# A change to a kernel

A Trainium2 kernel in Tile. Each change is traced through the code before it is run; then its result is given, and at the end why.

## The inputs

From the reference program:

~~~python
D_MODEL = 1024
BATCH = 1
SEQ = 256
DEPTH = 2
N_MEM = 256
EPS = 1e-6
NEG_INF = -1e30
Q_BLOCK = 128
DIFF_HEADS = 8
DIFF_QK_DIM = 64
DIFF_V_DIM = 2 * DIFF_QK_DIM
DIFF_QK_WIDTH = 2 * DIFF_HEADS * DIFF_QK_DIM
DIFF_WIDTH = DIFF_HEADS * DIFF_V_DIM
DIL_GROUPS = ((128, 1), (512, 4), (2048, 16))
N_DIL_GROUPS = len(DIL_GROUPS)
DIL_HEADS = 4
DIL_HEAD_DIM = 128
DIL_WIDTH = DIL_HEADS * DIL_HEAD_DIM
DIL_QKV_WIDTH = N_DIL_GROUPS * DIL_WIDTH
MEM_HEADS = 4
MEM_HEAD_DIM = 128
MEM_WIDTH = MEM_HEADS * MEM_HEAD_DIM
N_BRANCH = 3
REL_BUCKETS = 32
REL_MAX_DIST = 1024
N_BIAS_HEADS = DIFF_HEADS + N_DIL_GROUPS * DIL_HEADS
IN_SIZES = (DIFF_QK_WIDTH, DIFF_QK_WIDTH, DIFF_WIDTH, DIFF_WIDTH,
            DIL_QKV_WIDTH, DIL_QKV_WIDTH, DIL_QKV_WIDTH, DIL_WIDTH,
            MEM_WIDTH, MEM_WIDTH, N_BRANCH * D_MODEL)
N_IN = sum(IN_SIZES)
DEPTH_2 = 4
N_MIXERS = 3
HEAD_DIM = 64
RMS_EPS = 1e-6
SWA_Q_HEADS = D_MODEL // HEAD_DIM
SWA_KV_HEADS = SWA_Q_HEADS // 4
def setup_inputs(seed=0):
    out = dict(first_inputs(seed))
    for name, value in second_inputs(seed + 1).items():
        if name != "x":
            out[name + "_2"] = value
    return out
def setup_inputs(seed=0):
    import zlib
    import numpy as np
    out = dict(_drawn_inputs(seed))
    spreads = {}
    factors = {'g_norm': 3.313,
     'g_mem': 8.0,
     'swa_sinks_2': 8.0,
     'gla_b_gate_2': 5.036,
     'gla_head_norm_2': 5.271}
    for name, (base, spread) in spreads.items():
        noise = np.random.default_rng([zlib.crc32(name.encode()), seed]).standard_normal(out[name].shape)
        drawn = base * np.exp(spread * noise) if base else spread * noise
        out[name] = __import__('jax').numpy.asarray(drawn.astype(out[name].dtype))
    for name, factor in factors.items():
        out[name] = (out[name] * factor).astype(out[name].dtype)
    return out
~~~

## The kernel

This version passes the check below. Parts that the changes do not touch are left out, as marked.

~~~python
import math
from contextlib import ExitStack
import numpy as np
import concourse.bass as bass
import concourse.tile as tile
from concourse import mybir
from concourse._compat import with_exitstack
F32 = mybir.dt.float32
F32R = mybir.dt.float32r
U8 = mybir.dt.uint8
I32 = mybir.dt.int32
AF = mybir.ActivationFunctionType
ALU = mybir.AluOpType
AX = mybir.AxisListType
PSUM = bass.MemoryType.PSUM
D = 1024
T = 256
NKT = 8
DEPTH = 2
DEPTH_2 = 4
D_FF = 2816
NFF = D_FF // 128
EPS = 1e-6
NEG = -1e30
BIG = 3e38
DIL_SCALE = 128 ** -0.5
LAM_INIT = [0.8 - 0.6 * math.exp(-0.3 * l) for l in range(DEPTH)]
LEVELS = (32, 16, 8, 4, 2, 1)
HP = 400
HPX = 400
HPW = 400
ARAW = 2
AGATE = 4
TL = 1
SPLITS = 2
SPS = 1
SPO = 1
ASPL = 1
R_HEAVY = 0.45
R_LIGHT = 1.4
R_FFN = 1.25
R_MIX = 0.0
R_DIFF = 0.2
NU0 = 2
LIM = 6
JX = 0
JM = 1
U2 = (1, 2, 2)
U2F = 2
POFF = 0
GDMA = 0
GU = (9,)
GO = 0
LAGS = (3, 3)
LAGF = 2
SB = 8
GKM = 4
GKF = 4
S_ADA = 2
PTL = 1
LIMF = 4
R_GLA = 0.0
R_FOX = 0.0
SUM_POOL = 1
GATE1 = 1
GATE2 = 1
GK = 3
NSQ = 5
RAW = 3
WB = 4
PTMS = 1
SKB = 1
RSW = 0
PERM = np.concatenate([np.arange(0, T, 2), np.arange(1, T, 2)])
TE, TO = 256, 512
PV_GNORM, PV_GMEM, PV_GFIN = 0, 16, 32
PV_GAIN, PV_FIN2, PV_HN, PV_ADAB = 40, 104, 112, 114
PV_N = PV_ADAB + 4 * 48
# ... lines 79 to 82 left out
    def r(a, n):
        return np.arange(a, a + n)
# ... lines 85 to 102 left out
U_DIFF, U_DIL, U_MQ, U_DG, U_LG, U_MG, U_GATE = 0, 12, 30, 32, 36, 38, 40
SWA_ORDER = [8 * m + 4 * e + j for m in range(2) for j in range(4) for e in range(2)]
class Kern:
    def __init__(self, ctx, tc, a):
        self.ctx, self.tc, self.nc, self.a = ctx, tc, tc.nc, a
        nc = self.nc
        self.const = ctx.enter_context(tc.tile_pool(name="const", bufs=1))
        self.slab = ctx.enter_context(tc.tile_pool(name="slab", bufs=1))
        self.act = ctx.enter_context(tc.tile_pool(name="act", bufs=1))
        self.hp = ctx.enter_context(tc.tile_pool(name="hp", bufs=2))
        self.psms = ctx.enter_context(tc.tile_pool(name="psms", bufs=1, space=PSUM))
        self.psum = ctx.enter_context(tc.tile_pool(name="psum", bufs=1, space=PSUM))
        self.ffn, self.nmain = False, 0
        self.ada = self.ada_stream()
        self.cact = None
# ... lines 118 to 128 left out
    def uid(self, s):
        self.nuid += 1
        return f"{s}{self.nuid}"
    def ctile(self, shape, name, dt=F32):
        return self.const.tile(shape, dt, tag=name, name=name)
    def load_consts(self):
        nc, a = self.nc, self.a
        nc.scalar.preload_act_table_set("natural_log_exp_and_others")
        self.xT = self.ctile([128, NKT, T], "xT")
        for k in range(0, NKT, 2):
            nc.sync.dma_start(self.xT[:, k:k + 2], a["xT"][:, k:k + 2])
        self.pv = self.ctile([128, PV_N], "pv")
        nc.scalar.dma_start(self.pv, a["pv"])
        self.eps = self.ctile([128, 1], "eps")
        nc.gpsimd.memset(self.eps, EPS)
        self.eps2 = self.ctile([128, 1], "eps2")
        nc.gpsimd.memset(self.eps2, EPS * EPS)
        self.ones = {}
        for n in (1024, 256):
            t = self.ctile([128, 128], f"ones{n}")
            nc.gpsimd.memset(t, 1.0 / n)
            self.ones[n] = t
        self.ident = self.ctile([128, 128], "ident")
        nc.scalar.dma_start(self.ident, a["ident"])
        self.onesr = self.ctile([128, 128], "onesr", F32R)
        nc.scalar.activation(self.onesr, self.ones[1024], AF.Copy, scale=8.0)
        self.sinks = self.ctile([128, 2 * 16], "sinks")
        nc.scalar.dma_start(self.sinks, bass.AP(a["sinks"].tensor, 0, [[0, 128], [1, 32]]))
        self.nsinks = self.ctile([128, 2 * 16], "nsinks")
        nc.vector.tensor_scalar(self.nsinks, self.sinks, -1.0, None, ALU.mult)
    def split(self, src, H, L):
        i1 = self.nc.scalar.copy(H, src)
        i2 = self.nc.vector.tensor_sub(L, src, H.bitcast(F32))
        return i1.ins, i2.ins
    def load_slab(self, dram):
        nc, tc = self.nc, self.tc
        gate = self.gates.pop(0) if self.gates else ()
        raw = self.slab.tile([128, 2048], F32, tag="raw", name=self.uid("raw"), bufs=RAW)
        with ExitStack() as ctx:
            if GDMA:
                for ins in gate:
                    ctx.enter_context(tc.issue_after(ins))
            nc.sync.dma_start(raw, dram)
        with ExitStack() as ctx:
            for ins in gate:
                ctx.enter_context(tc.issue_after(ins))
            parts = self.split_slab(raw)
        self.credit += self.rate
        while self.credit >= 1:
            self.credit -= 1
            with tc.issue_after(self.slab_ins[0][1]):
                next(self.ada, None)
        return parts
    def split_slab(self, raw):
        parts = []
        for i in range(2):
            H = self.slab.tile([128, 1024], F32R, tag="wh", name=self.uid("wh"), bufs=WB)
            L = self.slab.tile([128, 1024], F32R, tag="wl", name=self.uid("wl"), bufs=WB)
            for q in range(self.splits):
                n = 1024 // self.splits
                c = slice(q * n, (q + 1) * n)
                ins = self.split(raw[:, i * 1024 + q * n:i * 1024 + (q + 1) * n], H[:, c], L[:, c])
                self.slab_ins[i * self.splits + q] = ins
            parts.append((H, L))
        return parts
    def ada_stream(self):
        nc, a = self.nc, self.a
        def fetch(src):
            raw = self.slab.tile([128, D], F32, tag="adaraw", name=self.uid("araw"), bufs=ARAW)
            nc.sync.dma_start(raw, src)
            return raw
        def accumulate(raw, i, g):
            col = PV_ADAB + i * 48 + g
            m = self.modc[i][:, g:g + 1]
            for q in range(ASPL):
                c = slice(q * D // ASPL, (q + 1) * D // ASPL)
                nc.vector.tensor_tensor_reduce(
                    out=raw[:, c], in0=raw[:, c], in1=self.cact[:, c], scale=1.0,
                    scalar=m if q else self.pv[:, col:col + 1],
                    op0=ALU.mult, op1=ALU.add, accum_out=m)
            if g == 47:
                self.ada_done = i + 1
        self.cact = self.ctile([128, D], "cact")
        craw = fetch(bass.AP(a["c"].tensor, 0, [[0, 128], [1, D]]))
        nc.scalar.activation(self.cact, craw, AF.Exp, scale=-1.0)
# ... lines 214 to 218 left out
        for i in range(DEPTH_2):
            self.modc[i] = self.ctile([128, 48], f"modc{i}")
            for g in range(48):
                cur = (fetch(a["ada"][i, g]), i, g)
# ... lines 223 to 228 left out
    def finish_ada(self, i):
        while self.ada_done <= i:
            next(self.ada)
    def ps(self, tag, name):
        return self.psum.tile([128, 512], F32, tag=tag, name=self.uid(name), bufs={"m": 2, "a": 4, "o": 1}[tag])
    def ps_main(self):
        self.nmain += 1
        return self.ps("o" if self.ffn and self.nmain % 3 == 0 else "m", "pm")
    def ps_out(self):
        return self.ps("o", "po")
    def ps_att(self):
        return self.ps("a", "pa")
    def mm3(self, out, wH, wL, xH, xL, start, stop, wfirst=True):
        nc = self.nc
        for i, (w, x) in enumerate(((wH, xH), (wL, xH), (wH, xL))):
            l, r = (w, x) if wfirst else (x, w)
            nc.tensor.matmul(out, l, r, start=start and i == 0, stop=stop and i == 2,
                             skip_group_check=True)
    def unit(self, dram, h, form, nkt=NKT):
        hH, hL = h
        parts = self.load_slab(dram)
        ps = self.ps_main()
        for hf in range(nkt // 4):
            H, L = parts[hf]
            for n in range(2):
                for k4 in range(4):
                    kt = hf * 4 + k4
                    st = kt == 0 and n == 0
                    sp = kt == nkt - 1
                    if form == "T":
                        c0 = k4 * 256 + n * 128
                        self.mm3(ps[:, n * 256:(n + 1) * 256], H[:, c0:c0 + 128],
                                 L[:, c0:c0 + 128], hH[:, kt, :], hL[:, kt, :], st, sp)
                    else:
                        c0 = k4 * 256
                        self.mm3(ps[:, n * 256:(n + 1) * 256], H[:, c0:c0 + 256],
                                 L[:, c0:c0 + 256], hH[:, kt, n * 128:(n + 1) * 128],
                                 hL[:, kt, n * 128:(n + 1) * 128], st, sp, wfirst=False)
        return ps
    def small_proj(self, wt, ncol, h, out):
        hH, hL = h
        H = self.act.tile([128, NKT, ncol], F32R, tag="swh", name=self.uid("swh"))
        L = self.act.tile([128, NKT, ncol], F32R, tag="swl", name=self.uid("swl"))
        self.split(wt, H, L)
        for kt in range(NKT):
            for i, (w, x) in enumerate(((H, hH), (L, hH), (H, hL))):
                self.nc.tensor.matmul(out, w[:, kt, :], x[:, kt, :],
                                      start=kt == 0 and i == 0, stop=kt == NKT - 1 and i == 2)
    def rstd_from(self, ps, n, out, bias=None):
        nc = self.nc
        nc.scalar.activation(out, ps, AF.Ln, bias=self.eps)
        if bias is None:
            nc.scalar.activation(out, out, AF.Exp, scale=-0.5)
        else:
            nc.scalar.activation(out, out, AF.Exp, scale=-0.5, bias=bias)
    def norm_begin(self, ms=None):
        self.ms = ms if ms is not None else self.psms.tile([128, 512], F32, tag="ms", name=self.uid("ms"))
        self.ms_pend = []
    def norm_feed(self, x, k, n=1, pool=True, gain=None, col=0, raw=False, lim=LIM):
        nc = self.nc
        for i in range(k, k + n):
            if i >= self.sqz:
                v = self.z()[:, 0:T]
            else:
                v = self.work.tile([128, T], F32, tag="sq1", name=self.uid("sq"), bufs=self.nsq)
            xi = x[:, (i - k) * T:(i - k + 1) * T]
            if gain is None:
                nc.scalar.activation(v, xi, AF.Square)
            else:
                nc.scalar.activation(v, xi, AF.Square, scale=gain[:, i:i + 1])
            if not pool:
                nc.tensor.matmul(self.ms[:, 0:T], self.ones[1024], v, start=i == 0, stop=i == NKT - 1)
            elif raw:
                self.ms_pend.append((v, col, i == 0))
            elif i < lim:
                if i == 0:
                    if col:
                        ssum = self.z()[:, 0:T]
                    else:
                        ssum = self.work.tile([128, T], F32, tag="ssum", name=self.uid("ssum"), bufs=1)
                    (nc.gpsimd if SUM_POOL else nc.vector).tensor_copy(ssum, v)
                    self.ms_pend.append((ssum, col, len(self.ms_pend) == 0))
                else:
                    ssum = next(p[0] for p in self.ms_pend if p[1] == col)
                    (nc.gpsimd if SUM_POOL else nc.vector).tensor_tensor(ssum, ssum, v, ALU.add)
            else:
                self.ms_pend.append((v, col, False))
    def norm_mm(self):
        for i, (v, col, first) in enumerate(self.ms_pend):
            with self.tc.high_priority(offset=HP):
                self.nc.tensor.matmul(self.ms[:, col:col + T], self.ones[1024], v, start=first,
                                      stop=i == len(self.ms_pend) - 1, skip_group_check=True)
        self.ms_pend = []
    def norm_rstd(self):
        rstd = self.work.tile([128, T], F32, tag="rstd", name=self.uid("rstd"), bufs=1)
        self.rstd_from(self.ms[:, 0:T], T, rstd)
        return rstd
    def preload_ln(self, after):
        with self.tc.issue_after(after.ins):
            self.nc.scalar.preload_act_table_set("natural_log_exp_and_others")
    def hs_full(self):
        H = self.hp.tile([128, NKT, T + 2], F32R, tag="gH", name=self.uid("gH"))
        L = self.hp.tile([128, NKT, T], F32R, tag="gL", name=self.uid("gL"))
        return H, L
    def hs_pair(self):
        H, L = self.hs_full()
        return H[:, :, 0:T], L
    def u_begin(self, gain, shift=None):
        nc = self.nc
        H, L = self.hs_full()
        self.u, self.ugain, self.ushift = (H, L), gain, shift
        if shift is not None:
            nc.vector.tensor_copy(H[:, :, T], shift)
            nc.vector.tensor_sub(H[:, :, T + 1], shift, H[:, :, T].bitcast(F32))
    def u_feed(self, x, k, perm=False):
        nc = self.nc
        H, L = self.u[0][:, k, 0:T], self.u[1][:, k, :]
        if perm:
            x, H, L = self.eo(x), self.nat(H), self.nat(L)
        g = self.ugain[:, k:k + 1]
        i1 = nc.scalar.activation(H, x, AF.Identity, scale=g)
        i2 = nc.vector.scalar_tensor_tensor(L, x, g, H.bitcast(F32), ALU.mult, ALU.subtract)
        self.ulast = (i1.ins, i2.ins)
    def eo(self, x):
        return x.rearrange("p (c i) -> p c i", c=2)
    def nat(self, x):
        return x.rearrange("p (i c) -> p c i", c=2)
    def u_units(self, drams, hook):
        out = []
        for i, dram in enumerate(drams):
            out.append(self.u_unit(dram, [self.ps_att(), self.ps_att()], None if i else hook))
        self.u = None
        return out
    def u_unit(self, dram, banks, hook=None):
        parts = self.load_slab(dram)
        if hook:
            self.gates = [self.ulast if GATE1 else ()]
        uH, uL = self.u
        nu = T if self.ushift is None else T + 2
        for hf in range(2):
            H, L = parts[hf]
            for n in range(2):
                for k4 in range(4):
                    kt = hf * 4 + k4
                    c = slice(k4 * 256 + n * 128, k4 * 256 + n * 128 + 128)
                    for i, (w, x) in enumerate(((H, uH[:, kt, 0:nu]), (L, uH[:, kt, 0:nu]), (H, uL[:, kt, :]))):
                        self.nc.tensor.matmul(banks[n][:, 0:nu if i < 2 else T], w[:, c], x,
                                              start=kt == 0 and i == 0, stop=kt == NKT - 1 and i == 2,
                                              skip_group_check=True)
            if hf == 0 and hook:
                hook()
        return banks
    def u_bias(self, ps):
        b = self.work.tile([128, 1], F32, tag="ub", name=self.uid("ub"), bufs=4)
        self.nc.vector.tensor_scalar(b, ps[:, T:T + 1], ps[:, T + 1:T + 2], None, ALU.add)
        return b
    def u_evac(self, banks, out, rstd):
        nc = self.nc
        for n, ps in enumerate(banks):
            o = out[:, n * T:(n + 1) * T]
            nc.vector.tensor_mul(o, ps[:, 0:T], rstd)
            nc.scalar.activation(o, o, AF.Identity, bias=self.u_bias(ps))
    def norm_split(self, *args, **kw):
        with self.tc.high_priority(offset=HP):
            return self.norm_split_(*args, **kw)
    def norm_split_(self, x, gain, shift=None, out=None, rstd=None, gk=GK):
        nc = self.nc
        if rstd is None:
            rstd = self.norm_rstd()
        H, L = out or self.hs_pair()
        for k in range(NKT):
            t = self.work.tile([128, T], F32, tag="hn", name=self.uid("hn"), bufs=2)
            xk = x[k // 2][:, (k % 2) * T:(k % 2 + 1) * T] if isinstance(x, list) else x[:, k, :]
            nc.vector.scalar_tensor_tensor(t, xk, gain[:, k:k + 1], rstd, ALU.mult, ALU.mult)
            if shift is None:
                ins = self.split(t, H[:, k, :], L[:, k, :])
                if k == GK and GATE2 and self.gates:
                    self.gates.append(ins)
            else:
                s = shift[:, k:k + 1]
                i1 = nc.scalar.activation(H[:, k, :], t, AF.Identity, bias=s)
                i2 = nc.vector.scalar_tensor_tensor(L[:, k, :], t, s, H[:, k, :].bitcast(F32),
                                                    ALU.add, ALU.subtract)
                if k == gk and GATE2:
                    self.gates.append((i1.ins, i2.ins))
        return H, L
    def z(self, ps=None, tag="z", bufs=None, rev=0):
        t = self.zp.tile([128, 512], F32, tag=tag, name=self.uid(tag), bufs=bufs)
        if ps is not None:
            if rev:
                self.rev_copy(t[:, 0:rev], ps[:, 0:rev])
            if rev < 512:
                self.nc.scalar.copy(t[:, rev:], ps[:, rev:])
        return t
    def z_pair(self, src, rev=0, tags=("z", "mrg"), bufs=(None, 4)):
        H, L = [self.zp.tile([128, 512], F32R, tag=t, name=self.uid(t), bufs=b) for t, b in zip(tags, bufs)]
        if rev:
            self.split(self.blk(src[:, 0:rev]), self.rev(H[:, 0:rev]), self.rev(L[:, 0:rev]))
        if rev < 512:
            self.split(src[:, rev:], H[:, rev:], L[:, rev:])
        return H, L
    def pt_pair(self, ps, rev=False):
        H, L = [self.work.tile([128, 512], F32R, tag=t, name=self.uid(t), bufs=b) for t, b in (("pt", 2), ("ptl", PTL))]
        if rev:
            self.split(self.blk(ps), self.rev(H), self.rev(L))
        else:
            self.split(ps, H, L)
        return H, L
    def blk(self, x):
        return x.rearrange("p (b t) -> p b t", t=128)
    def rev(self, x):
        return self.blk(x)[:, :, ::-1]
    def rev_copy(self, out, src):
        self.nc.scalar.copy(self.rev(out), self.blk(src))
    def block1(self):
        nc, tc, a = self.nc, self.tc, self.a
        self.nsq, self.sqz = 2, NKT
        with ExitStack() as ctx:
            self.hs = ctx.enter_context(tc.tile_pool(name="hs1", bufs=1))
            self.zp = ctx.enter_context(tc.tile_pool(name="z1", bufs=10))
            self.work = ctx.enter_context(tc.tile_pool(name="wk1", bufs=2))
            for l in range(DEPTH):
                self.mixer(l)
    def lambdas(self):
        nc, a = self.nc, self.a
        lamp = self.z().rearrange("p (l i d) -> p l i d", l=DEPTH, i=4)
        nc.scalar.dma_start(
            lamp, bass.AP(a["lam"].tensor, 0, [[0, 128], [256, DEPTH], [64, 4], [1, 64]]))
        prod = self.z()[:, 0:256].rearrange("p (l i d) -> p l i d", l=DEPTH, i=2)
        for l in range(DEPTH):
            for i in range(2):
                nc.vector.tensor_mul(prod[:, l, i], lamp[:, l, 2 * i], lamp[:, l, 2 * i + 1])
        dots = self.ctile([128, DEPTH * 2], "lamdots")
        nc.vector.tensor_reduce(dots, prod.rearrange("p l i d -> p (l i) d"), AX.X, ALU.add)
        le = self.ctile([128, DEPTH, 2], "lamexp")
        nc.scalar.activation(le.rearrange("p l i -> p (l i)"), dots, AF.Exp)
        self.nlam = self.ctile([128, DEPTH], "nlam")
        for l in range(DEPTH):
            nc.vector.scalar_tensor_tensor(
                self.nlam[:, l:l + 1], le[:, l, 1:2], -LAM_INIT[l], le[:, l, 0:1],
                ALU.add, ALU.subtract)
        self.lnlam = []
        for l in range(DEPTH):
            t = self.ctile([128, 1], f"lnlam{l}")
            nc.gpsimd.memset(t, math.log(0.5 * (1.0 - LAM_INIT[l])))
            self.lnlam.append(t)
    def toeplitz(self):
        nc, a = self.nc, self.a
        rel = self.work.tile([35, 20], F32, tag="rel", name="rel", bufs=1)
        oh = self.z()[:35, :511]
        nc.scalar.dma_start(rel, a["rel"])
        nc.scalar.dma_start(oh, a["onehot"])
        bs = self.work.tile([20, 1], F32, tag="bsc", name="bsc", bufs=1)
        nc.scalar.dma_start(bs, a["bscale"])
        ps = self.ps_att()
        nc.tensor.matmul(ps[:20, 0:511], rel, oh, start=True, stop=True)
        tb = self.z()[:20]
        nc.vector.tensor_scalar(tb[:, 0:511], ps[:20, 0:511], bs, None, ALU.mult)
        scr = a["scr_bias"]
        nc.scalar.dma_start(scr.rearrange("a (b c) -> a b c", b=1)[:, 0, 0:511], tb[:, 0:511])
        self.bias_dram = scr.tensor
    def toep_load(self, h):
        t = self.work.tile([128, 258], F32, tag="toep", name=self.uid("toep"), bufs=3)
        parts = [(h, 0, 0, 128), (h, 255, 128, 129)] if h < 12 else \
            [(h, 0, 0, 128), (h + 4, 0, 128, 128)]
        for hh, off, c0, n in parts:
            self.nc.scalar.dma_start(
                t[:, c0:c0 + n], bass.AP(self.bias_dram, hh * 512 + off, [[1, 128], [1, n]]))
        return t
    def toep_view(self, tp, c):
        if c == 1:
            return tp[:, 0:256]
        return tp.rearrange("p (b w) -> p b w", b=2)[:, :, 0:128]
    def keys(self, k, c):
        if c == 0:
            return k
        return k.rearrange("p (b w) -> p b w", b=2)[:, ::-1, :]
    def stile(self):
        return self.work.tile([128, 512], F32, tag="s", name=self.uid("s"), bufs=3)
    def col(self, n, tag, bufs=4):
        return self.work.tile([128, n], F32, tag=tag, name=self.uid(tag), bufs=bufs)
    def pt_evac(self, ps, n=512, rev=False):
        t = self.work.tile([128, 512], F32, tag="pt", name=self.uid("pt"), bufs=2)
        if rev:
            self.rev_copy(t[:, 0:n], ps[:, 0:n])
        else:
            self.nc.scalar.copy(t[:, 0:n], ps[:, 0:n])
        return t
    def ttr(self, s, ps, bias, scale, mx, init=BIG):
        self.nc.vector.tensor_tensor_reduce(
            out=s, in0=ps, in1=bias, scale=-scale, scalar=init, op0=ALU.add, op1=ALU.min,
            accum_out=mx)
    def diff_pair(self, l, u, zq, zk, zv):
        nc = self.nc
        O = self.ps_out()
        for e in range(2):
# ... lines 525 to 527 left out
            for c in range(2):
                S = self.ps_att()
# ... lines 530 to 549 left out
            PT = self.ps_att()
# ... lines 551 to 571 left out
    def dil_head(self, h, zqk, zv, O, e):
        nc = self.nc
        (q0, k0), q, k = zqk[0:2], zqk[2:4], zqk[4:6]
        tp, tp2 = self.toep_load(8 + h), self.toep_load(12 + h)
        ss = []
        for c in range(2):
            own = slice(c * 128, c * 128 + 128)
            S = self.ps_att()
# ... lines 580 to 614 left out
    def mem_head(self, q, k, v, O, e):
        nc = self.nc
        S = self.ps_att()
        for c in range(2):
            qc = [x[:, c * 128:(c + 1) * 128] for x in q]
            self.mm3(S[:, c * 256:(c + 1) * 256], qc[0], qc[1], k[0], k[1], True, True)
        mx, nm, den = self.col(2, "mm"), self.col(2, "nm"), self.col(2, "den")
        nc.vector.tensor_reduce(mx, S.rearrange("p (c k) -> p c k", c=2), AX.X, ALU.max)
        nc.vector.tensor_scalar(nm, mx, -DIL_SCALE, None, ALU.mult)
        s = self.stile()
        for c in range(2):
            cols = slice(c * 256, (c + 1) * 256)
            nc.scalar.activation(s[:, cols], S[:, cols], AF.Exp, scale=DIL_SCALE,
                                 bias=nm[:, c:c + 1], accum_out=den[:, c:c + 1])
        r = self.col(2, "r")
        nc.vector.reciprocal(r, den)
        PT = self.ps_att()
# ... lines 632 to 642 left out
    def gate_apply(self, ps, o, H, L):
        nc = self.nc
        t = self.work.tile([128, 512], F32, tag="gt", name=self.uid("gt"), bufs=2)
        nc.scalar.activation(t, ps, AF.Tanh, scale=0.5)
        nc.vector.scalar_tensor_tensor(t, t, 1.0, ps, ALU.add, ALU.mult)
        nc.vector.tensor_mul(t, t, o)
        self.split(t.rearrange("p (a b) -> p a b", a=2), H, L)
    def mem_load(self):
        memT = []
        for jj in range(4):
            t = self.z()
            self.nc.scalar.dma_start(t.rearrange("p (a b) -> p a b", a=2),
                                     self.a["memT"][:, 2 * jj:2 * jj + 2])
            memT.append(t)
        return memT
    def mem_norm(self, l, memT=None):
        memT = memT or self.mem_load()
        self.norm_begin(self.ps_att())
        for k in range(4):
            self.norm_feed(memT[k], 2 * k, 2, pool=l > 0)
        if l > 0:
            self.norm_mm()
        return self.norm_split_(memT, self.pv[:, PV_GMEM + 8 * l:PV_GMEM + 8 * l + 8])
    def mixer(self, l):
        nc, a = self.nc, self.a
        win = a["w_in"][l]
        ms_x = self.ms
        mks, mvs = [], []
        def mem_kv(mh):
            wkv = a["w_mem_kv"][l]
            t, b = ("mkv", "mkl"), (4, 4)
            mks.extend(self.z_pair(self.unit(wkv[i], mh, "T"), 0, t, b) for i in range(2))
            mvs.extend(self.z_pair(self.unit(wkv[2 + i], mh, "N"), 0, t, b) for i in range(2))
        q0 = None
        if l == 0:
            self.norm_begin()
            self.u_begin(self.pv[:, PV_GNORM:PV_GNORM + 8])
            self.sqz = 0
            for k in range(NKT):
                self.u_feed(self.xT[:, k, :], k)
                self.norm_feed(self.xT[:, k, :], k, raw=True)
            self.sqz = NKT
            q0 = self.u_unit(win[U_DIFF], [self.ps_att(), self.ps_att()], self.norm_mm)
            self.u = None
            self.toeplitz()
            self.lambdas()
            mem_t = self.mem_load()
        else:
            mem_kv(self.mh)
            self.ms = ms_x
        hloc = [self.hs.tile([128, NKT, T], F32R, tag=t, name=self.uid(t)) for t in ("hH", "hL")]
        with self.tc.high_priority(offset=HP):
            rstd = self.norm_rstd()
            h = self.norm_split_(self.xT, self.pv[:, PV_GNORM + 8 * l:PV_GNORM + 8 * l + 8], out=hloc, rstd=rstd)
        o_diff = []
        for u in range(4):
            if q0:
                zq = self.z()
                for n in range(2):
                    nc.vector.tensor_mul(zq[:, n * T:(n + 1) * T], q0[n][:, 0:T], rstd)
                q0 = None
                zq = self.z_pair(zq, rev=512)
            else:
                zq = self.z_pair(self.unit(win[U_DIFF + 3 * u], h, "T"), rev=512)
            zk = self.z_pair(self.unit(win[U_DIFF + 3 * u + 1], h, "T"))
            zv = self.z_pair(self.unit(win[U_DIFF + 3 * u + 2], h, "N"))
            self.rate = R_DIFF if l or u + 1 >= NU0 else 0.0
            if l == 0 and u == 0:
                self.mh = self.mem_norm(0, mem_t)
            if l == 0 and u == 1:
                mem_kv(self.mh)
            o_diff.append(self.diff_pair(l, u, zq, zk, zv))
        self.rate = R_HEAVY
        ogd, ogx = self.hs_pair(), self.hs_pair()
        merged = []
        for hp in range(2):
            qk, v = [], []
            for i in range(6):
                ps = self.unit(win[U_DIL + 9 * hp + i], h, "T")
                if i % 3 == 0:
                    t = self.z_pair(ps, 256)
                    qk += [[x[:, 0:256] for x in t], [x[:, 256:512] for x in t]]
                else:
                    t = self.z(ps, rev=(0, 512, 0)[i % 3])
                    qk += [t[:, 0:256], t[:, 256:512]]
            for i in range(3):
                ps = self.unit(win[U_DIL + 9 * hp + 6 + i], h, "N")
                v.append(self.z(ps) if i else self.z_pair(ps))
            def zv(e, g, kc, v=v):
                if g == 0:
                    return [x[:, kc * 256 + e * 128:kc * 256 + e * 128 + 128] for x in v[0]]
                return v[1 + e][:, kc * 256 + (g - 1) * 128:kc * 256 + g * 128]
            if hp == 0:
                for u in range(4):
                    self.rate = R_LIGHT
                    ps = self.unit(win[U_DG + u], h, "T")
                    self.rate = R_HEAVY
                    self.gate_apply(ps, o_diff[u], ogd[0][:, 2 * u:2 * u + 2],
                                    ogd[1][:, 2 * u:2 * u + 2])
            O = self.ps_out()
            for e in range(2):
                self.dil_head(2 * hp + e, qk[6 * e:6 * e + 6], zv, O, e)
            o = self.z(O, "od", 4)
            ps = self.unit(win[U_LG + hp], h, "T")
            self.gate_apply(ps, o, ogx[0][:, 2 * hp:2 * hp + 2], ogx[1][:, 2 * hp:2 * hp + 2])
        for hp in range(2):
            q = self.z_pair(self.unit(win[U_MQ + hp], h, "T"))
            O = self.ps_out()
            for e in range(2):
# ... lines 752 to 754 left out
            o = self.z(O, "od", 4)
            ps = self.unit(win[U_MG + hp], h, "T")
            self.gate_apply(ps, o, ogx[0][:, 4 + 2 * hp:6 + 2 * hp], ogx[1][:, 4 + 2 * hp:6 + 2 * hp])
        self.rate = R_LIGHT
        for j in range(4):
            mg = self.unit(win[U_GATE + j], h, "T")
            t = self.work.tile([128, 512], F32, tag="gt", name=self.uid("gt"), bufs=2)
            nc.scalar.activation(t, mg, AF.Tanh, scale=0.5)
# ... lines 763 to 767 left out
        for j in range(4):
            ts = []
            for b in range(2):
                mg = self.unit(win[U_GATE + 4 + 4 * b + j], h, "T")
                t = self.work.tile([128, 512], F32, tag="gt", name=self.uid("gt"), bufs=2)
# ... lines 773 to 775 left out
            for b in range(2):
                H, L = parts[b]
# ... lines 778 to 820 left out
    def block2(self):
        nc, tc, a = self.nc, self.tc, self.a
        with ExitStack() as ctx:
            self.cm = ctx.enter_context(tc.tile_pool(name="cm", bufs=1))
            def cload(name, shape, src, dt=F32):
                t = self.cm.tile(shape, dt, tag=name, name=name)
                nc.scalar.dma_start(t, src)
                return t
# ... lines 829 to 834 left out
            self.gmasks = self.cm.tile([128, 6, 128], U8, tag="gmask", name="gmask")
# ... lines 836 to 839 left out
            for i in range(DEPTH_2):
                for half in range(2):
                    self.nsq, self.ffn = 3 if (i, half) == (1, 0) else NSQ, half == 1
                    with ExitStack() as lctx:
                        self.zp = lctx.enter_context(tc.tile_pool(name=f"z2_{i}_{half}", bufs=1))
                        self.work = lctx.enter_context(tc.tile_pool(name=f"wk2_{i}_{half}", bufs=2))
                        (self.layer2a if half == 0 else self.layer2b)(i)
    def final_feed(self, k):
        nc = self.nc
        t = self.work.tile([128, T], F32, tag="hn", name=self.uid("hn"), bufs=2)
        nc.vector.tensor_scalar(t, self.xT[:, k, :], self.pv[:, PV_FIN2 + k:PV_FIN2 + k + 1], None, ALU.mult)
        if k % 4 == 0:
            self.fin.append([self.ps("m" if k == 0 else "a", "pf") for _ in range(2)])
        for c in range(2):
            nc.tensor.transpose(self.fin[-1][c][:, (k % 4) * 128:(k % 4) * 128 + 128],
                                t[:, c * 128:(c + 1) * 128], self.ident)
    def final(self):
# ... lines 857 to 862 left out
        rstd = self.work.tile([128, 2], F32, tag="rfin", name="rfin", bufs=1)
        self.rstd_from(self.ms[:, 0:2], 2, rstd)
        for half in range(2):
            for c in range(2):
                t = self.work.tile([128, 512], F32, tag="fout", name=self.uid("fout"), bufs=4)
# ... lines 868 to 874 left out
    def acc_banks(self, n=4):
        return [self.ps("a", "acc") for _ in range(n)]
    def kacc(self, banks, dram, xs, first, last, after=None):
        parts = self.load_slab(dram)
        for n in range(8):
            for i, (xH, xL) in enumerate(xs):
                H, L = parts[i]
                self.mm3(banks[n // 2][:, (n % 2) * 256:(n % 2) * 256 + 256],
                         H[:, n * 128:(n + 1) * 128], L[:, n * 128:(n + 1) * 128], xH, xL,
                         first and i == 0 and n % 2 == 0, last and i == 1)
            if after and n % 2 == 1:
                after(n - 1)
                after(n)
    def x_update(self, n, ps, g):
        xv = self.xT[:, n, :]
        if n == 0:
            self.norm_begin()
        with self.tc.high_priority(offset=HPX):
            self.nc.vector.scalar_tensor_tensor(xv, ps, g[:, n:n + 1], xv, ALU.mult, ALU.add)
            if self.u:
                self.u_feed(xv, n)
            self.norm_feed(xv, n, lim=LIMF if self.fin is not None else LIM)
            if self.fin is not None:
                self.final_feed(n)
    def out_proj(self, w, o, g):
        for j in range(4):
            if j < 3:
                ps = self.unit(w[j], o, "T")
                ps = [ps[:, n * T:(n + 1) * T] for n in range(2)]
            else:
                ps = self.unit2(w[j], o)
            for n in range(2):
                self.x_update(2 * j + n, ps[n], g)
    def unit2(self, dram, h):
        parts = self.load_slab(dram)
        out = []
        for n in range(2):
            ps = self.ps_att()
            for kt in range(NKT):
                H, L = parts[kt // 4]
                c = slice((kt % 4) * 256 + n * 128, (kt % 4) * 256 + n * 128 + 128)
                self.mm3(ps[:, 0:T], H[:, c], L[:, c], h[0][:, kt, :], h[1][:, kt, :],
                         kt == 0, kt == NKT - 1)
            out.append(ps[:, 0:T])
        return out
    def prep_layer(self, i):
        nc = self.nc
        self.finish_ada(i)
        m = self.modc[i]
        gp = self.gp = self.ctile([128, 16], f"gp{i}")
        for s in range(2):
            nc.vector.scalar_tensor_tensor(
                gp[:, 8 * s:8 * s + 8], m[:, 24 * s + 8:24 * s + 16], 1.0,
                self.pv[:, PV_GAIN + 16 * i + 8 * s:PV_GAIN + 16 * i + 8 * s + 8], ALU.add, ALU.mult)
    def join(self):
        nc, m = self.nc, self.modc[0]
        with self.tc.high_priority(offset=HP):
            self.sqz = NKT
            self.jr, rt, rn = [self.work.tile([128, T], F32, tag=t, name=t, bufs=1) for t in ("jr", "jt", "jn")]
# ... lines 934 to 941 left out
            H, L = self.hs_pair()
            for k in range(NKT):
                y = self.work.tile([128, T], F32, tag="hn", name=self.uid("hn"), bufs=2)
# ... lines 945 to 952 left out
    def join_x(self):
        nc = self.nc
        self.rstd_from(self.jr, T, self.jr)
        for k in range(NKT):
            t = self.work.tile([128, T], F32, tag="hn", name=self.uid("hx"), bufs=2)
            nc.vector.scalar_tensor_tensor(t, self.xT[:, k, :], self.pv[:, PV_GFIN + k:PV_GFIN + k + 1],
                                           self.jr, ALU.mult, ALU.mult)
            nc.gpsimd.tensor_copy(self.nat(self.xT[:, k, :]), self.eo(t))
# ... lines 961 to 964 left out
        def first(drams):
            ps = self.u_units(drams[:U2[kind]], self.norm_mm)
            if i == 0:
                h, rstd = self.join()
            else:
                with self.tc.high_priority(offset=HP):
                    rstd = self.norm_rstd()
                    h = self.norm_split_(self.xT, gp[:, 0:8], m[:, 0:8], rstd=rstd, gk=GKM if len(ps) > 1 else GK)
            return ps, rstd, h
# ... lines 974 to 976 left out
    def layer2b(self, i):
# ... lines 978 to 987 left out
        def upd(n):
            self.x_update(n, banks[n // 2][:, (n % 2) * 256:(n % 2) * 256 + 256], m[:, 40:48])
        def down(s):
            self.kacc(banks, a["w_down"][i, s], pend[s], s == 0, s == nslab - 1,
                      upd if s == nslab - 1 else None)
        for s in range(nslab):
# ... lines 994 to 997 left out
            for jj in (2 * s, 2 * s + 1):
                t = self.work.tile([128, T], F32, tag="ft", name=self.uid("ft"), bufs=2)
                if jj < U2F:
                    ub = ups[jj]
                    t2 = self.work.tile([128, T], F32, tag="hn", name=self.uid("hn"), bufs=2)
# ... lines 1003 to 1011 left out
                H = self.work.tile([128, T], F32R, tag="fh", name=self.uid("fh"), bufs=6)
                L = self.work.tile([128, T], F32R, tag="fl", name=self.uid("fl"), bufs=6)
# ... lines 1014 to 1030 left out
    def zt(self, shape, tag, bufs=1, dt=F32):
        return self.zp.tile(shape, dt, tag=tag, name=self.uid(tag), bufs=bufs)
    def o_tiles(self):
        return self.hs_pair()
    def split_att(self, O, o, u):
        self.split(O.rearrange("p (a b) -> p a b", a=2), o[0][:, 2 * u:2 * u + 2], o[1][:, 2 * u:2 * u + 2])
    def pair_scores(self, q, k):
        nc = self.nc
        S = [self.ps_att() for _ in range(2)]
        for c in range(2):
            for e in range(2):
                r0 = 64 * e
                nc.tensor.matmul(S[e][:, 128 * c:128 + 256 * c], q[r0:r0 + 64, 128 * c:128 * c + 128],
                                 k[r0:r0 + 64, 0:128 + 128 * c], start=True, stop=True)
        return S
    def head_attn(self, S, bias, init, s, nm, den):
        nc = self.nc
        for c, cols in enumerate((slice(0, 128), slice(128, 384))):
            self.ttr(s[:, cols], S[:, cols], bias[:, cols], 0.125, nm[:, c:c + 1], init)
        for c, cols in enumerate((slice(0, 128), slice(128, 384))):
            ins = nc.scalar.activation(s[:, cols], s[:, cols], AF.Exp, scale=-1.0, bias=nm[:, c:c + 1],
                                       accum_out=den[:, c:c + 1])
        self.att_ins = ins.ins
    def head_pv(self, s, r, v, O, e, o0):
        nc = self.nc
        if e < PTMS:
            PT = self.psms.tile([128, 512], F32, tag="ms", name=self.uid("pt"))
        else:
            PT = self.ps_att()
# ... lines 1060 to 1069 left out
    def rope(self, ps, out):
        nc = self.nc
        t = self.work.tile([128, 512], F32, tag="rt", name=self.uid("rt"), bufs=2)
        pv = ps.rearrange("p (c h x) -> p c h x", c=2, h=4)
# ... lines 1074 to 1084 left out
    def to_T(self, zn):
        PT = self.ps_att()
        zv = zn.rearrange("p (c x) -> p c x", c=2)
        for pp in range(2):
            for c in range(2):
                self.nc.tensor.transpose(PT[:, pp * 256 + c * 128:pp * 256 + c * 128 + 128],
                                         zv[:, c, pp * 128:(pp + 1) * 128], self.ident)
        t = self.zt([128, 512], "zT", bufs=3)
        self.nc.scalar.copy(t, PT)
        return t
    def swa(self, j, first):
# ... lines 1096 to 1098 left out
        ps, rstd, h = first((w[1], w[0]))
        def to_N(ps, tag):
            xT = self.zt([128, 512], tag, bufs=2)
            self.u_evac(ps, xT, rstd)
            PT = self.ps_att()
            for pp in range(2):
                for c in range(2):
                    nc.tensor.transpose(PT[:, c * 256 + pp * 128:c * 256 + pp * 128 + 128],
                                        xT[:, pp * 256 + c * 128:pp * 256 + c * 128 + 128], self.ident)
            return PT
# ... lines 1109 to 1118 left out
        for u in range(4):
# ... lines 1120 to 1125 left out
            if j == 0 and u == JM:
                mi = self.work.tile([128, 6, 128], I32, tag="mi", name="mi", bufs=1)
# ... lines 1128 to 1130 left out
            for pp in range(2):
                nm, den, r = self.col(4, "nm"), self.col(4, "den"), self.col(4, "r")
                mt = SWA_ORDER[4 * u + 2 * pp] // 8
                S = self.pair_scores(qT[:, pp * 256:(pp + 1) * 256], kT[:, mt * 256:(mt + 1) * 256])
                hd = []
                for e in range(2):
                    hh = SWA_ORDER[4 * u + 2 * pp + e]
                    s = self.work.tile([128, 384], F32, tag="s", name=self.uid("s"), bufs=SB)
# ... lines 1139 to 1162 left out
    def pair_pv(self, o, u, pp, hd, r):
        if pp == 0:
            self.O = self.ps_out()
        for e, (s, c0, zv) in enumerate(hd):
            self.head_pv(s, r[:, 2 * e:2 * e + 2],
                         lambda c: zv[:, c * 256 + c0:c * 256 + c0 + 64], self.O, e, pp * 256)
        if pp == 1:
            self.split_att(self.O, o, u)
    def fox(self, j, first):
        nc, a = self.nc, self.a
        wf, bf, tri = self.fox_wf, self.fox_bf, self.tri
        ups, rstd, h = first([a["fox_w"][j, i] for i in range(2)])
        kq0 = [self.zt([128, 512], t, bufs=2) for t in ("zk", "zq")[:len(ups)]]
        for ps, t in zip(ups, kq0):
            self.u_evac(ps, t, rstd)
        ps = self.ps_att()
# ... lines 1179 to 1212 left out
        for u in range(4):
# ... lines 1214 to 1220 left out
            for pp in range(2):
                nm, den, r = self.col(4, "nm"), self.col(4, "den"), self.col(4, "r")
                S = self.pair_scores(qT[:, pp * 256:(pp + 1) * 256], kT[:, pp * 256:(pp + 1) * 256])
                hd = []
                for e in range(2):
                    hh = 4 * u + 2 * pp + e
                    s = self.work.tile([128, 384], F32, tag="s", name=self.uid("s"), bufs=SB)
                    M = self.work.tile([128, 384], F32, tag="M", name=self.uid("M"), bufs=4)
# ... lines 1229 to 1241 left out
    def gla(self, j, first):
# ... lines 1243 to 1245 left out
        kps, rstd, h = first((w[2], w[3]))
        qT, kT = self.zt([128, 1024], "qT"), self.zt([128, 1024], "kT")
        for i, ps in enumerate(kps):
            self.u_evac(ps, kT[:, i * 512:(i + 1) * 512], rstd)
        ps = self.ps_att()
# ... lines 1251 to 1256 left out
        for c in range(2):
            zp = self.ps_att()
            nc.tensor.matmul(zp, aT[:, c * 128:(c + 1) * 128], wg, start=True, stop=True)
            t = self.work.tile([128, 512], F32, tag="gl", name=self.uid("gl"), bufs=2)
# ... lines 1261 to 1282 left out
        def vr_units():
            for u in range(4):
                yield nc.scalar.copy(v[:, u, :], self.unit(w[4 + u], h, "N"))
            for u in range(4):
                yield nc.scalar.copy(r[:, u, :], self.unit(w[8 + u], h, "T"))
# ... lines 1288 to 1290 left out
        def scores(X, Y):
            out = []
            for c in range(2):
                S = self.ps_att()
                for hh in range(4):
                    c0 = hh * 256 + c * 128
                    nc.tensor.matmul(S[:, hh * 128:(hh + 1) * 128], X[:, c0:c0 + 128],
                                     Y[:, c0:c0 + 128], start=True, stop=True)
                out.append(S.rearrange("p (h t) -> p h t", h=4))
            return out
# ... lines 1301 to 1303 left out
        for li, wd in enumerate(LEVELS):
            next(vr)
            E = self.work.tile([128, 1024], F32, tag="E", name=self.uid("E"), bufs=1)
            X = self.work.tile([128, 1024], F32, tag="X", name=self.uid("X"), bufs=1)
# ... lines 1308 to 1313 left out
            def half(t, s):
                return t.rearrange("p (n two w) -> p n two w", two=2, w=wd)[:, :, s, :]
# ... lines 1316 to 1325 left out
        E = self.work.tile([128, 1024], F32, tag="E", name=self.uid("E"), bufs=1)
# ... lines 1327 to 1335 left out
        kd = self.work.tile([128, 1024], F32, tag="X", name=self.uid("kd"), bufs=1)
# ... lines 1337 to 1344 left out
        for n in range(3):
            c, p0 = n // 2, 64 * (n % 2)
            s = self.zt([128, 1024], ("bT", "st1", "st2")[n]).rearrange("p (h e) -> p h e", h=4)
            for hp in range(2):
                U = self.ps_att()
# ... lines 1350 to 1364 left out
        def head_out(hh):
            O = self.ps_att()
# ... lines 1367 to 1379 left out
            sq = self.work.tile([128, 512], F32, tag="gl", name=self.uid("gl"), bufs=2)
# ... lines 1381 to 1386 left out
        def head_norm(hh, sq):
            ms = self.ps_main()
            for et in range(2):
                nc.tensor.matmul(ms[:, 0:256], self.ones[256], sq[:, et * 256:(et + 1) * 256],
                                 start=et == 0, stop=et == 1)
            rs = self.work.tile([128, 256], F32, tag="rs", name=self.uid("rs"), bufs=2)
            self.rstd_from(ms[:, 0:256], 256, rs)
            for et in range(2):
                x = ro[:, hh, et * 256:(et + 1) * 256]
                nc.vector.tensor_mul(x, x, rs)
                self.split(x, o[0][:, 2 * hh + et, :], o[1][:, 2 * hh + et, :])
# ... lines 1398 to 1404 left out
@with_exitstack
def fused_kernel(ctx, tc, a):
    k = Kern(ctx, tc, a)
    k.block1()
    k.block2()
def t5_bucket(rel):
    n = np.abs(rel)
    large = np.full(rel.shape, 8, np.int64)
    for i, e in enumerate(BUCKET_EDGES):
        large = np.where(n >= e, 9 + i, large)
    return np.where(rel > 0, 16, 0) + np.where(n < 8, n, large)
BUCKET_EDGES = (15, 27, 50, 91, 166, 305, 558)
# ... lines 1417 to 1448 left out
def units(w, width=256):
    *b, k, n = w.shape
    w = w.reshape(*b, k // 128, 128, n // width, width)
    nd = len(b)
    w = w.transpose(*range(nd), nd + 2, nd + 1, nd, nd + 3)
    return w.reshape(*b, n // width, 128, (k // 128) * width)
def kslabs(w):
    *b, k, n = w.shape
    w = w.reshape(*b, k // 256, 2, 128, n)
    nd = len(b)
    w = w.transpose(*range(nd), nd, nd + 2, nd + 1, nd + 3)
    return w.reshape(*b, k // 256, 128, 2 * n)
def colvec(v):
    v = v.reshape(-1, v.shape[-1] // 128, 128)
    return v.transpose(2, 0, 1).reshape(128, -1)
# ... lines 1464 to 1501 left out
def build(nc, arrays):
    a = {}
    for n, v in arrays.items():
        a[n] = nc.dram_tensor(n, v.shape, mybir.dt.from_np(v.dtype), kind="ExternalInput").ap()
    a["scr_bias"] = nc.dram_tensor("scr_bias", (20, 512), F32).ap()
    a["scr_fox"] = nc.dram_tensor("scr_fox", (1, 16, T), F32).ap()
    a["out"] = nc.dram_tensor("out_0_dram", (1, T, D), F32, kind="ExternalOutput").ap()
    with tile.TileContext(nc, schedule_with_timeline_sim=bool(TL)) as tc:
        fused_kernel(tc, a)
def kernel(**inputs):
    import concourse.bacc as _bacc
    from concourse.bass_utils import run_bass_kernel_spmd as _run
    arrays = layout({n: np.asarray(v) for n, v in inputs.items()})
    nc = _bacc.Bacc("TRN2", target_bir_lowering=False, num_devices=1)
    build(nc, arrays)
    r = _run(nc, [arrays], core_ids=[0])
    return r.results[0]["out_0_dram"]
~~~

## The check

Each version is built for the chip and then run in the instruction-level simulator with its race detector on. The run must end, and the outputs must be finite and agree with the reference within bounds. A version can fail by a data race, a semaphore race, a deadlock, NaN or inf, wrong values, a read of memory that it has not written, or a refusal by the build. The simulator fills memory that was never written with NaN and refuses most reads of bytes that still belong to an earlier tile. Tile gives a tile its slot at its first write; tiles of one tag take their slots in the order in which the code first writes them, while other ready work may be reordered; a deadlock over slots is found when the kernel is built.

## Change 1, to the kernel above

~~~diff
--- before.py
+++ after.py
@@ -33,6 +33,11 @@
 AGATE = 4
 TL = 1
 SPLITS = 2
+U2S = 2
+SRAW = 0
+SLIM = 6
+SQD = 2
+XORD = 1
 SPS = 1
 SPO = 1
 ASPL = 1
@@ -48,7 +53,6 @@
 U2 = (1, 2, 2)
 U2F = 2
 POFF = 0
-GDMA = 0
 GU = (9,)
 GO = 0
 LAGS = (3, 3)
@@ -135,10 +139,29 @@
         nc, a = self.nc, self.a
         nc.scalar.preload_act_table_set("natural_log_exp_and_others")
         self.xT = self.ctile([128, NKT, T], "xT")
-        for k in range(0, NKT, 2):
+        self.pv = self.ctile([128, PV_N], "pv")
+        self.raw0 = self.slab.tile([128, 2048], F32, tag="raw", name=self.uid("raw"), bufs=RAW)
+        w0 = a["w_in"][0, 0]
+        def xload(k):
             nc.sync.dma_start(self.xT[:, k:k + 2], a["xT"][:, k:k + 2])
-        self.pv = self.ctile([128, PV_N], "pv")
+        def wload(i):
+            nc.sync.dma_start(self.raw0[:, i * 1024:(i + 1) * 1024], w0[:, i * 1024:(i + 1) * 1024])
+        xload(0)
         nc.scalar.dma_start(self.pv, a["pv"])
+        xload(2)
+        if XORD == 1:
+            wload(0)
+            xload(4)
+            xload(6)
+        elif XORD == 2:
+            xload(4)
+            wload(0)
+            xload(6)
+        else:
+            xload(4)
+            xload(6)
+            wload(0)
+        wload(1)
         self.eps = self.ctile([128, 1], "eps")
         nc.gpsimd.memset(self.eps, EPS)
         self.eps2 = self.ctile([128, 1], "eps2")
@@ -163,11 +186,9 @@
     def load_slab(self, dram):
         nc, tc = self.nc, self.tc
         gate = self.gates.pop(0) if self.gates else ()
-        raw = self.slab.tile([128, 2048], F32, tag="raw", name=self.uid("raw"), bufs=RAW)
-        with ExitStack() as ctx:
-            if GDMA:
-                for ins in gate:
-                    ctx.enter_context(tc.issue_after(ins))
+        raw, self.raw0 = self.raw0, None
+        if raw is None:
+            raw = self.slab.tile([128, 2048], F32, tag="raw", name=self.uid("raw"), bufs=RAW)
             nc.sync.dma_start(raw, dram)
         with ExitStack() as ctx:
             for ins in gate:
@@ -284,7 +305,7 @@
     def norm_begin(self, ms=None):
         self.ms = ms if ms is not None else self.psms.tile([128, 512], F32, tag="ms", name=self.uid("ms"))
         self.ms_pend = []
-    def norm_feed(self, x, k, n=1, pool=True, gain=None, col=0, raw=False, lim=LIM):
+    def norm_feed(self, x, k, n=1, pool=True, gain=None, col=0, raw=False, lim=LIM, dve=False):
         nc = self.nc
         for i in range(k, k + n):
             if i >= self.sqz:
@@ -292,7 +313,9 @@
             else:
                 v = self.work.tile([128, T], F32, tag="sq1", name=self.uid("sq"), bufs=self.nsq)
             xi = x[:, (i - k) * T:(i - k + 1) * T]
-            if gain is None:
+            if dve:
+                nc.vector.tensor_mul(v, xi, xi)
+            elif gain is None:
                 nc.scalar.activation(v, xi, AF.Square)
             else:
                 nc.scalar.activation(v, xi, AF.Square, scale=gain[:, i:i + 1])
@@ -673,17 +696,16 @@
             t, b = ("mkv", "mkl"), (4, 4)
             mks.extend(self.z_pair(self.unit(wkv[i], mh, "T"), 0, t, b) for i in range(2))
             mvs.extend(self.z_pair(self.unit(wkv[2 + i], mh, "N"), 0, t, b) for i in range(2))
-        q0 = None
+        q0 = []
         if l == 0:
             self.norm_begin()
             self.u_begin(self.pv[:, PV_GNORM:PV_GNORM + 8])
             self.sqz = 0
             for k in range(NKT):
                 self.u_feed(self.xT[:, k, :], k)
-                self.norm_feed(self.xT[:, k, :], k, raw=True)
+                self.norm_feed(self.xT[:, k, :], k, raw=SRAW, lim=SLIM, dve=k % 8 < SQD)
             self.sqz = NKT
-            q0 = self.u_unit(win[U_DIFF], [self.ps_att(), self.ps_att()], self.norm_mm)
-            self.u = None
+            q0 = self.u_units([win[U_DIFF + i] for i in range(U2S)], self.norm_mm)
             self.toeplitz()
             self.lambdas()
             mem_t = self.mem_load()
@@ -696,15 +718,16 @@
             h = self.norm_split_(self.xT, self.pv[:, PV_GNORM + 8 * l:PV_GNORM + 8 * l + 8], out=hloc, rstd=rstd)
         o_diff = []
         for u in range(4):
-            if q0:
-                zq = self.z()
-                for n in range(2):
-                    nc.vector.tensor_mul(zq[:, n * T:(n + 1) * T], q0[n][:, 0:T], rstd)
-                q0 = None
-                zq = self.z_pair(zq, rev=512)
-            else:
-                zq = self.z_pair(self.unit(win[U_DIFF + 3 * u], h, "T"), rev=512)
-            zk = self.z_pair(self.unit(win[U_DIFF + 3 * u + 1], h, "T"))
+            qk = []
+            for i in range(2):
+                if q0:
+                    ps, t = q0.pop(0), self.z()
+                    for n in range(2):
+                        nc.vector.tensor_mul(t[:, n * T:(n + 1) * T], ps[n][:, 0:T], rstd)
+                else:
+                    t = self.unit(win[U_DIFF + 3 * u + i], h, "T")
+                qk.append(self.z_pair(t, 0 if i else 512))
+            zq, zk = qk
             zv = self.z_pair(self.unit(win[U_DIFF + 3 * u + 2], h, "N"))
             self.rate = R_DIFF if l or u + 1 >= NU0 else 0.0
             if l == 0 and u == 0:
~~~

### Trace

1. The hunks, in order.
- Constants: adds `U2S = 2`, `SRAW = 0`, `SLIM = 6`, `SQD = 2`, `XORD = 1`; drops `GDMA`.
- `load_consts`: allocates `self.raw0` (tag `raw`, 3 slots) and fills it with two DMAs, interleaved with the `xT` loads.
- `load_slab`: the first call consumes `self.raw0`; later calls allocate and load as before. The GDMA block goes.
- `norm_feed`: new `dve` flag; the square goes to VectorE as `tensor_mul(v, xi, xi)`.
- `mixer`, l = 0 feed: `raw=0`, `lim=6`, `dve` for k = 0 and 1. Squares take tag `z` (`sqz = 0`), the sum takes tag `ssum`.
- `mixer`: `q0` is now two units through `u_units`, each taking two PSUM tiles of tag `a`.
- `mixer` loop: both q and k of u = 0 come out of `q0` through `z` tiles.

2. Are the bytes of `raw0` the right ones? `w0 = a["w_in"][0, 0]`, and the first slab consumed is `win[U_DIFF]` with `U_DIFF = 0` and l = 0. `wload(0)` writes columns 0:1024 and `wload(1)` writes 1024:2048, so all 2048 are written. `split_slab` reads the same tile, and Tile tracks those dependencies. The call to `load_consts` and the setup of `nuid` sit in omitted lines of `__init__`, so the order of those two is not examined. After the first pop, `raw, self.raw0 = self.raw0, None` gives None and the ordinary path follows. With three `raw` slots this is ordinary rotation.

3. Is the removed GDMA block needed? It was guarded by `if GDMA:` with `GDMA = 0`, so it emitted nothing. The gate on the split remains in `for ins in gate:`.

4. Norm sums. For k = 0, `v` is written by VectorE and `ssum` gets a copy on GpSimd; the pending list is (ssum, 0, True). For k = 1..5, `v` is added to `ssum`. For k = 6 and 7, `(v, 0, False)` is appended. `norm_mm` then issues three matmuls: start on ssum, none on v6, stop on v7. The sum is right, and both operands of `tensor_mul` are SBUF fp32. GpSimd touches only SBUF here. `norm_feed`'s `v` tiles are eight `z` tiles, within the pool's ten.

5. Gates. The first `u_unit` sets `self.gates = [self.ulast ...]` after its own load; the second unit's load pops it. In `norm_split_` the condition `and self.gates` then finds an empty list and appends nothing. That only removes an ordering hint, and no data depends on it.

6. Units and the loop. For U2S = 2, `u_units` takes `win[0]` and `win[1]`, which are q and k of u = 0. In the loop, i = 0 pops the first and calls `z_pair(t, 512)`, i = 1 pops the second with rev 0; these match the old reversals. For u = 1..3 the list is empty and `self.unit(win[3u + i])` runs. In layer 1 `q0 = []`, so the same branch is taken. Values are as intended.

7. PSUM slots of tag `a`: `bufs={"m": 2, "a": 4, "o": 1}`. In l = 0 the first writes in code order are unit 0 banks b0 and b1, unit 1 banks b2 and b3, then the `ps = self.ps_att()` of `toeplitz`. Before the change only b0 and b1 were live there, so toeplitz had the third slot. Now b0..b3 fill all four, and toeplitz's tile is the fifth.

8. When does a slot come free? The only readers of b0..b3 are `nc.vector.tensor_mul(t[:, n * T:(n + 1) * T], ps[n][:, 0:T], rstd)` in the u = 0 pass, which follows `toeplitz()`, `lambdas()` and `mem_load()` in the code. That alone need not stall: `rstd` comes from `ms` (tag `ms`, its own bank) and does not need toeplitz, so other ready work could run the multiply early. The question is whether `t` can get a slot early.

9. `t` is `self.z()`, tag `z`. First writes of tag `z` in code order: eight squares; `oh` in toeplitz (DMA); `tb` in toeplitz; `lamp`; `prod`; four `memT` tiles; then `t`. The first write of `tb` is `nc.vector.tensor_scalar(tb[:, 0:511], ps[:20, 0:511], bs, None, ALU.mult)`, which reads toeplitz's `ps`.
Tiles of one tag are first written in code order, so `t` cannot be first written before `tb`.

10. The cycle, followed round:
- toeplitz's matmul needs an `a` slot, so b0 or another of the four must be released;
- b0's release needs the multiply into `t`;
- the multiply is the first write of `t`, which must follow that of `tb`;
- `tb` needs toeplitz's matmul.

Does any other line break it? `tb` has a `z` slot available (8 squares + `oh` + `tb` = 10), so lack of `z` space is not what holds it; the matmul is. Nothing else reads b0..b3, and `high_priority` around the norm does not cover those multiplies and could not supply the PSUM slot. Making the second unit's banks wait instead is also excluded: b2 and b3 are written before toeplitz's tile in tag `a`. The cycle closes on every schedule.

11. Contrast with two of the two-unit users in block 2: `fox` evacuates with `self.u_evac(ps, t, rstd)` before its `ps = self.ps_att()`, and `gla` does the same, so four live banks are harmless there. In the mixer, `toeplitz()` stands between filling and evacuation.

12. Weighing. The prefetch, the VectorE squares, the shortened sum and the loop rewrite all come out sound on the printed lines. The fault is the slot cycle between tag `a` (four of four held by `q0`) and tag `z` (`t` behind `tb`). A deadlock over slots is found when the kernel is built, before any simulation, so no wrong value or race can be met earlier. The forecast is a deadlock.

Verdict before the run: it deadlocks (chance of passing: 6 in 100).

### Result

The version deadlocked.

~~~text
DeadlockException: Deadlock detected!
Tile araw351_2026 (needed by I-2027, InstDMACopy from kernel.py::219) is waiting for a slot of tag 'adaraw' of pool 'slab' (bufs=2); all of that tag's slots are held by araw212_1229, araw288_1695.
Tile pa28_286 (needed by I-287, InstMatmult from kernel.py::507) is waiting for a slot of tag 'a' of pool 'psum' (bufs=4); all of that tag's slots are held by pa14_151, pa15_152, pa20_216, pa21_217.
Tile pm129_702 (needed by I-703, InstMatmult from kernel.py::266) is waiting for a slot of tag 'm' of pool 'psum' (bufs=2); all of that tag's slots are held by pm121_635, pm58_382.
Tile wh141_824 (needed by I-826, InstTensorCopy from kernel.py::183) is waiting for a slot of tag 'wh' of pool 'slab' (bufs=4); all of that tag's slots are held by wh125_690, wh127_696, wh133_757, wh135_763.
Tile raw164_1023 (needed by I-1024, InstDMACopy from kernel.py::192) is waiting for a slot of tag 'raw' of pool 'slab' (bufs=3); all of that tag's slots are held by raw140_822, raw148_889, raw156_956.
If the tiles on a line above must be live at the same time, raise bufs= for their tag or give some of them another tag.
  line 1539, in kernel: build(nc, arrays)
  line 1532, in build: with tile.TileContext(nc, schedule_with_timeline_sim=bool(TL)) as tc:
~~~

## Trying a fix

Steps 7 to 10 found this cycle. The message's second line shows it: `pa28_286`, the tile of the `toeplitz` matmul at line 507, waits while `pa14_151`, `pa15_152`, `pa20_216` and `pa21_217`, the four `q0` banks, fill tag `a`. A repair needs another bank; tag `o` is idle until `diff_pair`.

~~~diff
--- before.py
+++ after.py
@@ -504,5 +504,5 @@
         bs = self.work.tile([20, 1], F32, tag="bsc", name="bsc", bufs=1)
         nc.scalar.dma_start(bs, a["bscale"])
-        ps = self.ps_att()
+        ps = self.ps_out()
         nc.tensor.matmul(ps[:20, 0:511], rel, oh, start=True, stop=True)
         tb = self.z()[:20]
~~~

The `toeplitz` tile becomes the first of tag `o`, so `tb` no longer waits for `q0`, and the multiplies into `t` can follow. `diff_pair` takes that one slot only after `tb` has been read. Tag `z` then holds four `memT` tiles, two `t` tiles and three H tiles, nine of ten. PSUM stays at eight banks. Remaining risk: omitted lines and a second fault that the build stop hid. Chance of passing: 88 in 100.

The patched version passed the check.

The run confirms that giving `toeplitz` a bank outside tag `a` cures the fault for the check; the patched version was not run on a chip. The forecast's "only after `tb` has been read" is false: the slot comes free once the bank has been read into `tb`. The change stays whole. The first `diff_pair` output in tag `o` must now come after the read of `toeplitz`'s bank; the lines of `diff_pair` left out do not show whether it ever waits for that. The forecast's "A repair needs another bank" is too strict: evacuating `q0` before `toeplitz()` is another place to mend.

## Why change 1 failed

The check's text gives the deciding rule: tiles of one tag are first written in code order, so early readiness of the multiply into `t` cannot carry it past `tb`. The message names no `z` tile; the `z` leg follows from that rule and from the printed order of the first writes, and the patched run agrees with it. The original kernel also ran `toeplitz` before the multiply, but held two banks of tag `a`, leaving two free.

On a chip. The build stops while the instructions are being ordered, so no program exists and nothing reaches a chip.

The trace in hindsight. Steps 7 to 10 decided it and hold. The message confirms the four holders and the waiting matmul. It lists no waiting `z` tile, which fits step 10's count of 8 squares plus `oh` plus `tb` in 10 slots. Step 2 left `nuid` and the call to `load_consts` to omitted lines, and step 11 does not look at `join`, part of which is left out. The patched version keeps the `raw0` prefetch, the `SLIM` sum and the VectorE squares with `SQD = 2`, and passes, which settles the doubt of step 2 for the check. No second fault showed.

To carry over. When a change holds more tiles of one tag across an intervening helper, count that helper's allocations from the same tag, then check whether the freeing instruction depends on the helper, either by data or because it is the first write of a tile whose tag places it, in code order, behind a tile that the helper writes.
